# A change to a kernel

A Trainium2 kernel in raw Bass. Each change is traced through the code before it is run; then its result is given, and at the end why.

## The inputs

From the reference program:

~~~python
D_MODEL = 1024
BATCH = 1
SEQ = 512
DEPTH = 2
HEAD_DIM = 64
H_A = D_MODEL // HEAD_DIM
KV_A = 4
G_A = H_A // KV_A
WINDOW_A = 128
BLOCK_A = 128
H_B = D_MODEL // HEAD_DIM
DILATED_GROUPS = ((128, 1), (512, 4), (2048, 16))
N_GROUPS_B = len(DILATED_GROUPS)
BLOCK_B = 64
D_FF = -(-8 * D_MODEL // (3 * 256)) * 256
RMS_EPS = 1e-6
NEG = -1e30
DEPTH_2 = 1
CTX_LEN = 256
GRID_W = 64
H_M = 8
D_HM = 64
W_M = H_M * D_HM
H_R = 8
D_HR = 64
W_R = H_R * D_HR
MIX_W = W_M + W_R
W_LORA = 64
A_LORA = 64
G_LORA = 128
CONV_K = 3
CONV_CH = 2 * W_M + 3 * W_R
SECTION_WIDTHS = (W_M, W_M, W_R, W_R, W_R, W_M, W_M, 4 * H_M, W_LORA, W_LORA, A_LORA, G_LORA)
IN_COLS = sum(SECTION_WIDTHS)
SPLIT_POINTS = tuple(int(v) for v in np.cumsum(SECTION_WIDTHS)[:-1])
CHUNK = 64
N_GROUPS = 4
E_PER_GROUP = 8
N_EXPERTS = N_GROUPS * E_PER_GROUP
TOP_K_IN_GROUP = 2
D_EXPERT = 512
MOE_BLOCK = 256
ALPHA = (2.0 * DEPTH_2) ** 0.25
BETA = (8.0 * DEPTH_2) ** -0.25
DECAY_SCALE = math.exp(-0.5)
def setup_inputs(seed=0):
    out = dict(first_inputs(seed))
    for name, value in second_inputs(seed + 1).items():
        if name != "x":
            out[name + "_2"] = value
    return out
def setup_inputs(seed=0):
    import zlib
    import numpy as np
    out = dict(_drawn_inputs(seed))
    spreads = {}
    factors = {'norm_mix': 3.337,
     'sink_a': 21.344,
     'ctx_2': 3.955,
     'c_ctx_2': 3.542,
     'm_bias_i_2': 14.157,
     'm_bias_f_2': 2.698,
     'm_norm_w_2': 4.641,
     'r_kk_2': 138.409,
     'r_ka_2': 3.158,
     'r_norm_w_2': 4.119,
     'r_norm_b_2': 19.394,
     'ln2_b_2': 2.823,
     'rt_g_b_2': 19.681,
     'rt_e_b_2': 14.563}
    for name, (base, spread) in spreads.items():
        noise = np.random.default_rng([zlib.crc32(name.encode()), seed]).standard_normal(out[name].shape)
        drawn = base * np.exp(spread * noise) if base else spread * noise
        out[name] = jnp.asarray(drawn.astype(out[name].dtype))
    for name, factor in factors.items():
        out[name] = (out[name] * factor).astype(out[name].dtype)
    return out
~~~

## The kernel

This version passes the check below. Parts that the changes do not touch are left out, as marked.

~~~python
from contextlib import ExitStack
import numpy as np
import concourse.bass as bass
from concourse import mybir
F32 = mybir.dt.float32
F32R = mybir.dt.float32r
U32 = mybir.dt.uint32
ALU = mybir.AluOpType
ACT = mybir.ActivationFunctionType
AX = mybir.AxisListType
P = 128
D = 1024
DC = D // P
# ... lines 14 to 19 left out
BLOCKS = 16
UNIT = BLOCKS * P
RING = 4
EPS = 1e-6
FAR = 1e33
U_QKV_A = 12 * DC // BLOCKS
U_OUT = DC * DC // BLOCKS
U_GATE_UP = FC
# ... lines 28 to 33 stand in the diff
        self.hi_ready, self.lo_ready = hi_ready, lo_ready
        self.at, self.split, self.whole_units = 0, 0, 0
    def arrived(self, pe, j, i):
        n = self.at + i
        pe.wait_ge(self.loaded[n % RING], 16 * (j + (n // RING + 1)))
        return self.ring[n % RING]
    def write_hi(self, act, j, i):
        n = self.at + i
        act.wait_ge(self.loaded[n % RING], 16 * (j + (n // RING + 1)))
        if n >= 2:
            act.wait_ge(self.used, j * RING + (n - 1))
        act.copy(self.hi[n % 2][:, :], self.ring[n % RING][:, :]).then_inc(self.hi_ready, 1)
    def write_lo(self, pool, j, i):
        n = self.at + i
        pool.wait_ge(self.hi_ready, j * RING + (self.split_at(n) + 1))
        pool.tensor_tensor(self.lo[n % RING][:, :], self.ring[n % RING][:, :],
                           self.hi[n % 2][:, :].bitcast(F32), ALU.subtract).then_inc(self.lo_ready, 1)
# ... lines 51 to 59 left out
    def load(self, sp, n):
        sp.dma_start(self.ring[n % RING][:, :], self.stream[n]).then_inc(self.loaded[n % RING], 16)
    def feed(self, sp, units, ahead=RING, first=0):
# ... lines 63 to 77 left out
def over(eng, count, step, body, least=2):
    whole = count // step if count // step >= least else 0
    if whole:
        with eng.Fori(0, whole) as j:
# ... lines 82 to 89 left out
class Core:
    def __init__(self, nc):
        self.nc, self.retired = nc, []
    def semaphores(self, name, names):
        fresh = [self.nc.alloc_semaphore(f"{name}_{n}") for n in names]
        if self.retired:
            self.nc.clear_and_free_semaphores(self.retired)
        self.retired = fresh
        return fresh
class Normed:
    NAMES = ("h_hi_ready", "h_lo_ready", "summed", "mean_ready", "root_ready", "rstd_ready", "turned", "columns_ready")
    def __init__(self, ctx, nc, c, x, h, gain, name, columns=0, fresh=False):
        self.c, self.x, self.h, self.gain, self.columns, self.fresh = c, x, h, gain, columns, fresh
        self.squares = ctx.enter_context(nc.sbuf_tensor(f"{name}_squares", [P, 2, T], F32)) if fresh else None
    def names(self):
        return self.NAMES + (Squares.NAMES if self.fresh else ())
    def use(self, semaphores):
        n = len(self.NAMES)
        (self.h_hi_ready, self.h_lo_ready, self.summed, self.mean_ready, self.root_ready, self.rstd_ready, self.turned,
         self.columns_ready) = semaphores[:n]
        if self.fresh:
            self.sq = Squares(self.c, self.x, self.squares, semaphores[n:n + 2])
        return semaphores[len(self.names()):]
# ... lines 113 to 135 stand in the diff
        dve.wait_ge(self.rstd_ready, 1)
        if self.columns:
            dve.wait_ge(self.turned, 1)
            for n in range(self.columns):
                col = c.bank[6 + n].rearrange("p (t i) -> p t i", i=P)[:, :, 0]
                dve.tensor_copy(c.rstd_columns[:, n, :], col).then_inc(self.columns_ready, 1)
            dve.wait_ge(self.columns_ready, self.columns)
    def mean(self, dve):
        dve.wait_ge(self.summed, 1)
        dve.tensor_scalar(self.c.rstd[:, :], self.c.bank[5], 1.0 / D, EPS, ALU.mult, ALU.add).then_inc(self.mean_ready, 1)
    def tensor(self, pe):
        if self.fresh:
            pe.wait_ge(self.sq.added, DC)
        pe.matmul(self.c.bank[5], self.c.ones[:, :], self.c.squares[:, :], start=True, stop=True).then_inc(self.summed, 1)
    def turn(self, pe):
        pe.wait_ge(self.rstd_ready, 1)
        for n in range(self.columns):
            for t in range(TT):
                tokens = self.c.rstd[:, t * P:(t + 1) * P] if n == 0 else self.c.rstd[:, :].rearrange("p (i r) -> p r i", r=4)[:, t, :]
                m = pe.transpose(self.c.bank[6 + n][:, t * P:(t + 1) * P], tokens, self.c.ident[:, :])
        m.then_inc(self.turned, 1)
class Squares:
    NAMES = ("squared", "added_up")
# ... lines 159 to 161 left out
    def square(self, act, k):
        if k >= 2:
            act.wait_ge(self.added, k - 1)
        act.activation(self.tmp[:, k % 2, :], self.x[:, k, :], ACT.Square).then_inc(self.squared, 1)
    def add(self, dve, k):
        dve.wait_ge(self.squared, k + 1)
        total = self.c.squares[:, :]
        if k == 0:
            dve.tensor_copy(total, self.tmp[:, 0, :]).then_inc(self.added, 1)
        else:
            dve.wait_ge(self.added, k)
            dve.tensor_tensor(total, total, self.tmp[:, k % 2, :], ALU.add).then_inc(self.added, 1)
def ffn_stage(nc, c, w, h, x, gain, name, next_gain=None, ahead=1):
    with ExitStack() as ctx:
        def sb(n, shape, dt=F32):
            return ctx.enter_context(nc.sbuf_tensor(f"{name}_{n}", shape, dt))
        hidden = sb("hidden_hi", [P, FC, T], F32R), sb("hidden_lo", [P, FC, T], F32R)
        silu, whole = sb("silu", [P, 2, T]), sb("whole", [P, 2, T])
        normed, squares_of = Normed(ctx, nc, c, x, h, gain, name), sb("squares", [P, 2, T])
        zsum = sb("zsum", [P, T]) if next_gain is not None else None
        squares, added_up, gated, up_ready, z_added, sums_done, *rest = c.semaphores(
            name, ("squared", "added_up", "gated", "up_ready", "z_added", "sums_done") + normed.names() + ("gate_done", "silu_ready", "whole_ready", "hidden_hi_ready",
                   "hidden_ready", "down_done", "added"))
        sq = Squares(c, x, squares_of, (squares, added_up))
        gate_done, silu_ready, whole_ready, hidden_hi_ready, hidden_ready, down_done, added = normed.use(rest)
        bank = c.bank
        units = U_GATE_UP + U_DOWN
        with nc.Block() as block:
# ... lines 190 to 193 left out
            def _(pool):
                over(pool, units - w.split + ahead, RING, lambda j, i: w.write_lo(pool, j, w.split + i))
            @block.tensor
            def _(pe):
                def gate_up(first, j, i):
# ... lines 199 to 201 left out
                    for half in range(2):
                        for k in range(DC):
                            b = (half * DC + k) * P
                            if first + i == 0 and half == 0:
                                pe.wait_ge(normed.h_lo_ready, k + 1)
# ... lines 207 to 209 left out
                normed.tensor(pe)
# ... lines 211 to 213 left out
                pe.wait_ge(normed.mean_ready, 1)
# ... lines 215 to 230 left out
                if next_gain is not None:
                    pe.wait_ge(z_added, DC)
                    pe.matmul(bank[7], c.ones[:, :], zsum[:, :], start=True, stop=True).then_inc(sums_done, 1)
                    pe.wait_ge(sq.added, DC)
                    pe.matmul(bank[6], c.ones[:, :], c.squares[:, :], start=True, stop=True).then_inc(sums_done, 1)
            @block.scalar
            def _(act):
                for k in range(DC):
                    normed.scalar(act, k)
                w.write_hi(act, 0, 1)
                normed.root(act)
                def one(j, i):
                    act.wait_ge(gated, j * RING + (i + 1))
                    act.activation(silu[:, i % 2, :], silu[:, i % 2, :], ACT.Silu).then_inc(silu_ready, 1)
                    w.write_hi(act, j, i + 2)
# ... lines 246 to 249 left out
                for m_ in range(DC):
                    until = min(units + ahead, FC + (FC * (m_ + 1) - 1) // BLOCKS + 2)
                    for n in range(at, until):
                        w.write_hi(act, 0, n)
                    at = until
                    act.wait_ge(added, m_ + 1)
                    sq.square(act, m_)
            @block.vector
            def _(dve):
                normed.vector(dve)
# ... lines 260 to 271 left out
                for m_ in range(DC):
# ... lines 273 to 277 left out
                    if next_gain is not None:
                        col = c.cols[:, next_gain + m_:next_gain + m_ + 1]
                        dve.wait_ge(added, m_ + 1)
                        if m_ == 0:
                            dve.tensor_scalar(zsum[:, :], x[:, 0, :], col, None, ALU.mult).then_inc(z_added, 1)
# ... lines 283 to 290 left out
class ContextNorm:
    NAMES = ("ctx_summed", "ctx_mean_ready", "ctx_centered", "ctx_squared", "ctx_square_summed", "ctx_var_ready", "ctx_root_ready",
# ... lines 293 to 332 left out
    def square(self, act):
        for k in range(DC):
            act.wait_ge(self.centered, k + 1)
            act.activation(self.squares[:, k, :], self.src[:, k, :], ACT.Square).then_inc(self.squared, 1)
# ... lines 337 to 349 left out
def out_stage(nc, c, w, o, parts, x, name, kept=None, context=None):
    BANKS = 7 if context else 8
    with ExitStack() as ctx:
        chunk_done, added, o_hi_ready, o_ready, x_back, squared, added_up, *more = c.semaphores(
            name, ("chunk_done", "added", "o_hi_ready", "o_ready", "x_back", "squared", "added_up") + (ContextNorm.NAMES if context else ()))
        sq = Squares(c, x, ctx.enter_context(nc.sbuf_tensor(f"{name}_squares", [P, 2, T], F32)), (squared, added_up))
        bank = c.bank
        if context:
            context.use(more)
        with nc.Block() as block:
# ... lines 360 to 372 left out
            def _(pool):
                for n in range(w.split, U_OUT + 1):
                    w.write_lo(pool, 0, n)
            @block.scalar
            def _(act):
                for k in range(DC):
                    act.copy(parts[0][:, k, :], o[:, k, :]).then_inc(o_hi_ready, 1)
                w.write_hi(act, 0, 1)
                if context:
                    context.square(act)
                w.write_hi(act, 0, 2)
                w.write_hi(act, 0, 3)
                for m_ in range(DC):
# ... lines 386 to 389 left out
                    if m_ == 4:
                        w.write_hi(act, 0, U_OUT)
                    act.wait_ge(added, m_ + 1)
                    sq.square(act, m_)
# ... lines 394 to 412 left out
            def _(dve):
# ... lines 414 to 420 left out
                for m_ in range(DC):
# ... lines 422 to 426 left out
                    if m_ >= 1:
                        sq.add(dve, m_ - 1)
# ... lines 429 to 432 left out
                sq.add(dve, DC - 1)
    w.end(U_OUT, 1)
def project_a_stage(nc, c, w, h, x, gain, q, k_, v, scale, constants):
    KVC = 2
    bank = c.bank
    with ExitStack() as ctx:
        normed = Normed(ctx, nc, c, x, h, gain, "proj_a", columns=1, fresh=True)
        fresh = c.semaphores("proj_a", normed.names() + ("chunk_done", "copied", "v_done", "v_copied", "scale_loaded",
                                                        "constants_loaded"))
        chunk_done, copied, v_done, v_copied, scale_loaded, constants_loaded = normed.use(fresh)
        with nc.Block() as block:
            @block.sync
            def _(sp):
                sp.dma_start(scale[0], scale[1]).then_inc(scale_loaded, 16)
                for to, of in constants:
                    sp.dma_start(to, of).then_inc(constants_loaded, 16)
                w.feed(sp, U_QKV_A)
# ... lines 450 to 465 stand in the diff
                    for k in range(DC):
                        if m_ == 0:
                            pe.wait_ge(normed.h_lo_ready, k + 1)
                        b = (m_ % 2 * DC + k) * P
                        m = product(pe, bank[m_ % 4][:, :], [part[:, b:b + P] for part in unit], [part[:, k, :] for part in h],
                                    k == 0, k == DC - 1)
                    m.then_inc((chunk_done, w.used)[m_ % 2], 1)
                unit = w.parts(pe, 0, U_QKV_A - 1)
                pe.wait_ge(normed.columns_ready, 1)
                for t in range(TT):
                    for k in range(DC):
                        m = product(pe, bank[4 + t][:, 0:2 * P], [part[:, k, t * P:(t + 1) * P] for part in h],
                                    [part[:, 2 * k * P:2 * (k + 1) * P] for part in unit], k == 0, k == DC - 1)
                    m.then_inc(v_done if t < TT - 1 else w.used, 1)
# ... lines 480 to 495 stand in the diff
                        dve.wait_ge(chunk_done, m_ // 2 + 1)
                    else:
                        dve.wait_ge(w.used, w.at + m_ // 2 + 1)
                    if m_ < DC:
                        dve.scalar_tensor_tensor(out=q[:, m_, :], in0=bank[m_ % 4][:, :], scalar=scale[0][:, m_:m_ + 1], in1=c.rstd[:, :],
                                                 op0=ALU.mult, op1=ALU.mult).then_inc(copied, 1)
                    else:
                        dve.tensor_tensor(k_[:, m_ - DC, :], bank[m_ % 4][:, :], c.rstd[:, :], ALU.mult).then_inc(copied, 1)
                for t in range(TT):
                    if t < TT - 1:
                        dve.wait_ge(v_done, t + 1)
                    else:
                        dve.wait_ge(w.used, w.at + U_QKV_A)
                    dve.tensor_scalar(v[:, t, :], bank[4 + t][:, 0:2 * P], c.rstd_columns[:, 0, t:t + 1], None, ALU.mult).then_inc(v_copied, 1)
    w.end(U_QKV_A)
ADA_TILES = 4
ADA_WIDE = P // ADA_TILES
class Modulation:
    NAMES = ("cleared", "spread_ready", "pick_ready", "rows_turned", "strips_added", "mod_ready", "mod1_ready")
    def __init__(self, ctx, nc, c, w, cond, bias, mod, mod1):
        def sb(n, shape):
            return ctx.enter_context(nc.sbuf_tensor(f"ada_{n}", shape, F32))
# ... lines 518 to 545 left out
    def prepare(self, dve):
        dve.memset(self.spread[:, :, :], 0.0).then_inc(self.cleared, 1)
        dve.tensor_reduce(self.pick[:, :], self.c.ident[:, :].rearrange("p (n q) -> p q n", q=ADA_WIDE), AX.X, ALU.add).then_inc(self.pick_ready, 1)
# ... lines 549 to 561 left out
def attention_stage(nc, c, w, items, name, sink, project=None, modulation=None):
# ... lines 563 to 568 left out
    with ExitStack() as ctx:
        def sb(n, shape):
            return ctx.enter_context(nc.sbuf_tensor(f"{name}_{n}", shape, F32))
# ... lines 572 to 574 left out
        (scores_done, biased, negtop_ready, sink_shifted, prob_ready, sunk_ready, total_ready, rden_ready, prob_scaled,
         turned, probT_ready, out_done, out_copied, pair_chunk_done, pair_chunk_copied, *more) = c.semaphores(name, (
             "scores_done", "biased", "negtop_ready", "sink_shifted", "prob_ready", "sunk_ready", "total_ready",
             "rden_ready", "prob_scaled", "turned", "probT_ready", "out_done", "out_copied", "pair_chunk_done",
# ... lines 579 to 599 left out
        with nc.Block() as block:
# ... lines 601 to 608 left out
            if project:
                @block.gpsimd
                def _(pool):
                    for n in range(w.split, project.units + 1):
                        w.write_lo(pool, 0, n)
            if modulation:
                @block.gpsimd
                def _(pool):
                    w.write_lo(pool, 0, U_ADA)
            @block.tensor
            def _(pe):
# ... lines 620 to 629 left out
                def transposes(i, half):
# ... lines 631 to 637 left out
                    m.then_inc(turned, 1)
# ... lines 639 to 679 left out
            def _(dve):
# ... lines 681 to 700 left out
                for i in range(N + LAG + 1):
                    if i < N:
                        it = items[i]
                        dve.wait_ge(scores_done, i + 1)
                        if i >= SB:
                            dve.wait_ge(turned, 2 * (i - SB) + 2)
# ... lines 707 to 728 left out
            def _(act):
# ... lines 730 to 733 left out
                for i in range(N + LAG):
# ... lines 735 to 748 left out
                    if i >= LAG:
# ... lines 750 to 752 left out
                        for half in HALVES:
                            act.wait_ge(turned, 2 * (i - LAG) + half + 1)
# ... lines 755 to 773 left out
def attention_b_items(qk, v, dist, o):
    items = []
    for m in range(DC):
        heads = [2 * m, 2 * m + 1]
        rows = [slice(half * DH, (half + 1) * DH) for half in range(2)]
        cols = [slice(h * DH, (h + 1) * DH) for h in heads]
# ... lines 780 to 790 left out
class ProjectB:
# ... lines 792 to 794 left out
    def copy(self, eng, w, pair, j, done, copied):
        n = pair * self.chunks + j
        if n % 2 == 0:
            eng.wait_ge(done, n // 2 + 1)
        else:
            eng.wait_ge(w.used, w.at + n // 2 + 1)
# ... lines 801 to 804 left out
        if j % 2 == 0:
            eng.scalar_tensor_tensor(out=dst, in0=src, scalar=self.scale[:, pair:pair + 1], in1=rstd, op0=ALU.mult, op1=ALU.mult).then_inc(copied, 1)
        else:
            eng.tensor_tensor(dst, src, rstd, ALU.mult).then_inc(copied, 1)
def values_b_stage(nc, c, w, h, x, gain, v, dist, constants):
    with ExitStack() as ctx:
        normed = Normed(ctx, nc, c, x, h, gain, "v_b", columns=2)
        whole_dist = ctx.enter_context(nc.sbuf_tensor("whole_dist", [P, TT, T + 2 * P], F32))
        copied_act, copied_dve, dist_loaded, dist_ready, constants_loaded = normed.use(c.semaphores(
            "v_b", normed.names() + ("copied_act", "copied_dve", "dist_loaded", "dist_ready", "constants_loaded")))
        def columns(n, t):
            return c.rstd_columns[:, min(n // 2, 1), t:t + 1]
        with nc.Block() as block:
# ... lines 818 to 829 left out
            def _(pe):
                normed.tensor(pe)
                for n in range(6):
                    g = n // 2
                    if n == 1:
                        normed.turn(pe)
                        pe.wait_ge(normed.columns_ready, 2)
# ... lines 837 to 839 left out
                    for k in range(DC):
                        if k % 4 == 0:
                            unit = w.parts(pe, 0, 2 * n + k // 4)
                        if n == 0:
                            pe.wait_ge(normed.h_lo_ready, k + 1)
# ... lines 845 to 852 left out
            def _(act):
# ... lines 854 to 857 left out
                for n in range(6):
# ... lines 859 to 861 left out
                    if n == 0:
                        act.wait_ge(normed.columns_ready, 2)
                    act.wait_ge(w.used, w.at + 2 * n + 2)
                    for t in range(2):
                        act.activation(v[:, n // 2, t, n % 2 * T:(n % 2 + 1) * T], c.bank[n % 2 * 4 + t][:, :], ACT.Copy,
                                       scale=columns(n, t)).then_inc(copied_act, 1)
# ... lines 868 to 881 left out
NH = 8
CTX = 256
TA = CTX + T
# ... lines 885 to 887 left out
CONV_CHUNKS = 5 * MC
# ... lines 889 to 902 left out
class Entry:
    NAMES = ("zeroed", "mean_ready", "floor_ready", "power_ready", "power_root_ready", "x_scale_ready", "centered", "squared", "square_summed",
# ... lines 905 to 907 left out
        self.z, self.sq = room[:, 0:DC, :], room[:, DC:DC + 2, :]
# ... lines 909 to 914 left out
    def load(self, sp):
        for to, of in self.loads:
            sp.dma_start(to, of).then_inc(self.loaded, 16)
# ... lines 918 to 923 left out
    def tensor(self, pe):
        for k in range(DC):
            pe.wait_ge(self.squared, k + 1)
            pe.matmul(self.c.bank[4], self.c.ones[:, :], self.sq[:, k % 2, :], start=(k == 0), stop=(k == DC - 1)).then_inc(self.square_summed, 1)
    def scalar(self, act):
        for k in range(DC):
# ... lines 930 to 932 left out
            act.activation(self.sq[:, k % 2, :], self.z[:, k, :], ACT.Square).then_inc(self.squared, 1)
# ... lines 934 to 942 left out
    def vector(self, dve):
        c = self.c
        dve.tensor_scalar(self.mean, c.bank[7], 1.0 / D, None, ALU.mult).then_inc(self.mean_ready, 1)
        dve.wait_ge(self.mean_ready, 1)
        for k in range(DC):
            dve.scalar_tensor_tensor(out=self.z[:, k, :], in0=self.x[:, k, :], scalar=self.gain(k), in1=self.mean, op0=ALU.mult,
                                     op1=ALU.subtract).then_inc(self.centered, 1)
        dve.tensor_scalar(self.floor, c.bank[6], LN_EPS / D, LN_EPS * EPS, ALU.mult, ALU.add).then_inc(self.floor_ready, 1)
        dve.tensor_scalar(self.x_scale, c.bank[6], 1.0 / D, EPS, ALU.mult, ALU.add).then_inc(self.power_ready, 1)
        for grid, seq in self.pads:
            dve.memset(grid[:, :, :], 0.0).then_inc(self.zeroed, 1)
            dve.memset(seq[:, :], 0.0).then_inc(self.zeroed, 1)
        dve.wait_ge(self.floor_ready, 1)
        dve.wait_ge(self.square_summed, DC)
        dve.scalar_tensor_tensor(out=self.z_scale, in0=c.bank[4], scalar=1.0 / D, in1=self.floor, op0=ALU.mult, op1=ALU.add).then_inc(self.var_ready, 1)
        dve.wait_ge(self.var_root_ready, 1)
        dve.reciprocal(self.z_scale, self.z_scale).then_inc(self.scale_ready, 1)
        dve.wait_ge(self.scale_ready, 1)
        dve.wait_ge(self.centered, DC)
        def low(k):
            dve.wait_ge(self.h_hi_ready, k + 1)
            dve.tensor_tensor(self.h[1][k][:, CTX:TA], self.z[:, k, :], self.h[0][k][:, CTX:TA].bitcast(F32), ALU.subtract).then_inc(self.h_lo_ready, 1)
        for k in range(DC):
            dve.tensor_tensor(self.z[:, k, :], self.z[:, k, :], self.z_scale, ALU.mult).then_inc(self.scaled, 1)
            if k >= 2:
                low(k - 2)
        low(DC - 2)
        low(DC - 1)
        dve.wait_ge(self.power_root_ready, 1)
        dve.reciprocal(self.x_scale, self.x_scale).then_inc(self.x_scale_ready, 1)
        dve.wait_ge(self.x_scale_ready, 1)
        for k in range(DC):
            dve.scalar_tensor_tensor(out=self.x[:, k, :], in0=self.x[:, k, :], scalar=self.gain(k), in1=self.x_scale, op0=ALU.mult,
                                     op1=ALU.mult).then_inc(self.x_ready, 1)
# ... lines 977 to 979 left out
def chain_of(eng, sem):
    count = [0]
    def step(ins, wait=True):
        ins.then_inc(sem, 1)
        count[0] += 1
        if wait:
            eng.wait_ge(sem, count[0])
# ... lines 987 to 989 left out
class Gates:
# ... lines 991 to 997 left out
    def use(self, semaphores):
        (self.dve_step, self.neg_ready, self.exp_ready, self.ln_ready, self.pre_ready, self.post_ready, self.turned, self.cleared) = semaphores
    def vector(self, dve):
        R = slice(0, GR)
        u, g, small = self.u, self.g, self.small
        low, m, b, reset = (x[R, :] for x in (self.low, self.m, self.b, self.reset))
        def tiles(x):
            return x.rearrange("p (j t) -> p j t", t=P)
        step = chain_of(dve, self.dve_step)
        dve.memset(g.bm[:, :], 0.0).then_inc(self.cleared, 1)
        dve.memset(g.inter[:, :], 0.0).then_inc(self.cleared, 1)
        dve.wait_ge(self.cleared, 2)
        step(dve.memset(reset, 1.0))
        step(dve.memset(self.reset[0:32, 0:TA:P], 0.0))
        step(dve.memset(self.reset[32:GR, P - 1:TA:P], 0.0))
        step(dve.tensor_scalar(low, u.lf[R, :], 0.0, None, ALU.min))
        dve.scalar_tensor_tensor(out=b, in0=low, scalar=2.0, in1=u.lf[R, :], op0=ALU.mult, op1=ALU.subtract).then_inc(self.neg_ready, 1)
        dve.wait_ge(self.ln_ready, 1)
        step(dve.tensor_tensor(low, low, b, ALU.subtract))
        for side, rev in ((slice(0, 32), False), (slice(32, GR), True)):
            if not rev:
                step(dve.tensor_tensor_scan(self.m[side, :], self.low[side, :], u.li[side, :], 0.0, ALU.add, ALU.max))
                step(dve.tensor_tensor_scan(self.b[side, :], self.reset[side, :], self.low[side, :], 0.0, ALU.mult, ALU.add))
            else:
                for lo, hi, init in ((0, CTX, 0.0), (CTX, TA, self.m[side, 0:1])):
                    def back(x):
                        return x[side, lo:hi][:, ::-1]
                    step(dve.tensor_tensor_scan(back(self.m), back(self.low), back(u.li), init, ALU.add, ALU.max))
                    step(dve.tensor_tensor_scan(back(self.b), back(self.reset), back(self.low), 0.0, ALU.mult, ALU.add))
        step(dve.tensor_tensor(low, u.li[R, :], b, ALU.subtract))
        step(dve.tensor_tensor(b, b, m, ALU.subtract))
        step(dve.memset(small[:, :, :], 0.0))
        for d in range(2):
            side = slice(SIDE[d], SIDE[d] + 8)
            end = 0 if d else P - 1
            step(dve.tensor_copy(small[side, 1, :], g.bm[side, end:TA:P]))
            for before, tile in zip(ORDER[d], ORDER[d][1:]):
                at = before * P + end
                step(dve.tensor_copy(small[side, 0, tile:tile + 1], self.m[side, at:at + 1]))
        step(dve.tensor_tensor(tiles(g.inter[R, :]), tiles(b), small[:, 0, :].unsqueeze(2).broadcast_to([GR, TAT, P]), ALU.add))
        step(dve.tensor_tensor(tiles(reset), tiles(low), small[:, 1, :].unsqueeze(2).broadcast_to([GR, TAT, P]), ALU.add))
        dve.tensor_scalar(m, m, -1.0, None, ALU.mult).then_inc(self.pre_ready, 1)
# ... lines 1040 to 1049 left out
    def tensor(self, pe, c):
        pe.wait_ge(self.post_ready, 3)
        pe.wait_ge(self.pre_ready, 1)
        for n in range(3 * TAT):
            a, t = n // TAT, n % TAT
            pe.matmul(c.bank[6 + n // 9][:, n % 9 * GR:(n % 9 + 1) * GR], self.g.rows[a][0:GR, t * P:(t + 1) * P],
                      c.ident[0:GR, 0:GR], start=True, stop=True).then_inc(self.turned, 1)
def project_in_stage(nc, c, w, h, u, pads, entry, gates, constants):
# ... lines 1058 to 1070 left out
    def complete(eng, n):
        if ends[n]:
            eng.wait_ge(w.used, w.at + chunk_of[n] // 2 + 1)
        else:
            eng.wait_ge(chunk_done, sum(not e for e in ends[:n + 1]))
# ... lines 1076 to 1079 left out
    with nc.Block() as block:
# ... lines 1081 to 1170 left out
        def _(dve):
            entry.vector(dve)
            for m in range(CONV_CHUNKS):
# ... lines 1174 to 1178 left out
                def weight(dy, dx):
                    col = COLS["conv"] + (3 * dy + dx) * CONV_CHUNKS + m
# ... lines 1181 to 1236 left out
def mlstm_stage(nc, c, u, g, hsum):
    with ExitStack() as ctx:
        def sb(n, shape):
            return ctx.enter_context(nc.sbuf_tensor(f"ml_{n}", shape, F32))
# ... lines 1241 to 1399 left out
def rwkv_prepare_stage(nc, c, u, r, f):
    N = 2 * MC
    RB = 2
    with ExitStack() as ctx:
        def sb(n, shape):
            return ctx.enter_context(nc.sbuf_tensor(f"rp_{n}", shape, F32))
# ... lines 1406 to 1414 left out
        sq = early[:, 0:2 * TA].rearrange("p (i t) -> p i t", t=TA)
# ... lines 1416 to 1427 left out
        col = lambda name, m: c.cols[:, COLS[name] + m:COLS[name] + m + 1]
# ... lines 1429 to 1677 left out
def rwkv_stage(nc, c, r, f, masks, hsum, mixed, mo, room):
    with ExitStack() as ctx:
        def sb(n, shape, dt=F32):
            return ctx.enter_context(nc.sbuf_tensor(f"rw_{n}", shape, dt))
# ... lines 1682 to 1691 left out
        sq, st = base[0][:, :, :].rearrange("p h e -> p (h e)"), sb("st", [P, TT, 4, NH])
# ... lines 1693 to 1695 left out
        fresh = c.semaphores("rw", [f"{n}{d}" for n in names for d in both] + ["norm_step", "var_ready", "root_ready", "normed", "turned", "mixed", "masks_loaded",
# ... lines 1697 to 1701 left out
        norm_step, var_ready, root_ready, normed, turned, mixed_ready, masks_loaded, x_taken = fresh[2 * len(names):]
# ... lines 1703 to 2106 left out
class HeadNorm:
    NAMES = ("hn_heads_ready", "hn_summed", "hn_centered", "hn_squared", "hn_square_summed", "hn_var_ready", "hn_root_ready", "hn_rstd_ready",
             "hn_gain_ready", "hn_spread", "hn_shift_ready", "hn_scaled", "hn_gained", "hn_mixed_ready", "x_back")
    EARLY = 5
    def __init__(self, ctx, nc, c, mixed, g, bonus):
        self.c, self.g, self.bonus = c, g, bonus
        self.y = [mixed[:, MC + m, :] for m in range(MC)]
        self.sq, self.gain = (ctx.enter_context(nc.sbuf_tensor(f"hn_{n}", [P, MC, T], F32)) for n in ("sq", "gain"))
        self.rstd = ctx.enter_context(nc.sbuf_tensor("hn_rstd", [P, T], F32))
        self.heads = ctx.enter_context(nc.sbuf_tensor("hn_heads", [P, MC, P], F32))
# ... lines 2117 to 2121 left out
    def col(self, name, m):
# ... lines 2123 to 2138 left out
    def vector(self, dve):
        c = self.c
        for m in range(MC):
            dve.wait_ge(self.summed, m + 1)
            dve.scalar_tensor_tensor(out=self.y[m], in0=c.bank[6 + m % 2], scalar=-1.0 / DH, in1=self.y[m], op0=ALU.mult, op1=ALU.add).then_inc(self.centered, 1)
        dve.tensor_copy(self.heads.rearrange("p m (a q) -> p (m a) q", a=2),
                        c.ident[:, 0:P:16].unsqueeze(2).broadcast_to([P, 2 * MC, DH])).then_inc(self.heads_ready, 1)
        dve.wait_ge(self.square_summed, MC)
        dve.tensor_scalar(self.rstd[:, :], c.bank[5], 1.0 / DH, GN_EPS, ALU.mult, ALU.add).then_inc(self.var_ready, 1)
        for m in range(MC - 2):
            self.shift(dve, m)
        dve.wait_ge(self.root_ready, 1)
        dve.reciprocal(self.rstd[:, :], self.rstd[:, :]).then_inc(self.rstd_ready, 1)
        for m in range(MC - 2, MC):
            self.shift(dve, m)
        dve.wait_ge(self.centered, MC)
        for m in range(MC):
            dve.wait_ge(self.spread, m + 1)
            dve.tensor_tensor(self.y[m], self.y[m], c.bank[6 + m % 2], ALU.mult).then_inc(self.scaled, 1)
            dve.wait_ge(self.scaled, m + 1)
            dve.wait_ge(self.gain_ready, m + 1)
            dve.tensor_tensor(self.y[m], self.y[m], self.gain[:, m, :], ALU.mult).then_inc(self.gained, 1)
            dve.wait_ge(self.gained, m + 1)
            dve.wait_ge(self.shift_ready, m + 1)
            dve.tensor_tensor(self.y[m], self.y[m], self.bonus[:, m, :], ALU.add).then_inc(self.mixed_ready, 1)
# ... lines 2164 to 2174 left out
class Norm:
    NAMES = ("summed", "centered", "squared", "square_summed", "var_ready", "root_ready", "rstd_ready", "scaled", "placed")
# ... lines 2177 to 2184 left out
    def sum_chunk(self, pe, k):
        pe.matmul(self.sums, self.c.ones[:, :], self.src[:, k, :], start=(k == 0), stop=(k == DC - 1)).then_inc(self.summed, 1)
    def sum_squares(self, pe):
        for k in range(DC):
            pe.wait_ge(self.squared, k + 1)
            pe.matmul(self.squares, self.c.ones[:, :], self.tmp[:, k % 2, :], start=(k == 0), stop=(k == DC - 1)).then_inc(self.square_summed, 1)
# ... lines 2191 to 2201 left out
    def vector(self, dve):
        dve.wait_ge(self.summed, DC)
        for k in range(DC):
            dve.scalar_tensor_tensor(out=self.mid[:, k, :], in0=self.sums, scalar=-1.0 / D, in1=self.src[:, k, :], op0=ALU.mult,
                                     op1=ALU.add).then_inc(self.centered, 1)
        dve.wait_ge(self.square_summed, DC)
        dve.tensor_scalar(self.rstd, self.squares, 1.0 / D, LN_EPS, ALU.mult, ALU.add).then_inc(self.var_ready, 1)
        dve.wait_ge(self.root_ready, 1)
        dve.reciprocal(self.rstd, self.rstd).then_inc(self.rstd_ready, 1)
        dve.wait_ge(self.rstd_ready, 1)
        dve.wait_ge(self.centered, DC)
        for k in range(DC):
            dve.tensor_tensor(self.mid[:, k, :], self.mid[:, k, :], self.rstd, ALU.mult).then_inc(self.scaled, 1)
NOBODY = 1 << 20
def route_stage(nc, c, w, o, x, kept, g, bonus, gate, first, second, h, consts, loads, route, tokens):
    NR = E_GROUPS + EXPERTS
    rt, rt_bias, iota, earlier, pairs = consts
    with ExitStack() as ctx:
        def sb(n, shape, dt=F32):
            return ctx.enter_context(nc.sbuf_tensor(f"rt_{n}", shape, dt))
# ... lines 2222 to 2231 left out
        fresh = c.semaphores("route", [f"first_{n}" for n in Norm.NAMES] + [f"second_{n}" for n in Norm.NAMES] + list(HeadNorm.NAMES) + [
# ... lines 2233 to 2236 left out
        before, total = c.bank[0][:, 0:TT * EXPERTS], c.bank[0][:, 256:256 + EXPERTS]
        logits, small, SLOTS_AT = c.bank[4][0:NR, :], c.bank[5][:, 0:TT * NR], c.bank[1][:, 0:2 * P]
        TURN = c.wide[1], c.wide[3]
        with nc.Block() as block:
# ... lines 2241 to 2253 left out
            def _(pe):
# ... lines 2255 to 2296 left out
                for t in range(TT):
# ... lines 2298 to 2301 left out
                    mm.then_inc(turned, 1)
# ... lines 2303 to 2402 left out
            def _(act):
# ... lines 2404 to 2411 left out
                for t in range(TT):
# ... lines 2413 to 2415 left out
                    act.wait_ge(turned, t + 1)
# ... lines 2417 to 2422 left out
def experts_stage(nc, c, w, route, tokens, pair_rows):
    ALL = U_EXPERT * EXPERTS
    base = w.at
    with ExitStack() as ctx:
        def sb(n, shape, dt=F32):
            return ctx.enter_context(nc.sbuf_tensor(f"ex_{n}", shape, dt))
# ... lines 2429 to 2633 left out
def tail_stage(nc, c, route, pair_rows, x, gate, scale, shift, out):
    with ExitStack() as ctx:
        def sb(n, shape):
            return ctx.enter_context(nc.sbuf_tensor(f"tail_{n}", shape, F32))
        both, squares, rstd = sb("both", [P, TT, 2, D]), sb("squares", [P, 2, T]), sb("rstd", [P, T])
        norm = Norm(c, x, x, x, scale, shift, c.bank[0], c.bank[1], squares, rstd[:, :])
        fresh = norm.use(c.semaphores("tail", [f"norm_{n}" for n in Norm.NAMES] + [f"loaded{t}" for t in range(TT)] + [
            "grown", "scaled", "summed", "turned", "added", "stored"]))
        loaded, (grown, scaled, summed, turned, added, stored) = fresh[:TT], fresh[TT:]
        with nc.Block() as block:
# ... lines 2644 to 2658 left out
            def _(dve):
# ... lines 2660 to 2665 left out
                for k in range(DC):
                    dve.wait_ge(turned, k + 1)
# ... lines 2668 to 2672 left out
            def _(pe):
                for t in range(TT):
                    pe.wait_ge(summed, t + 1)
                    for k in range(DC):
                        mm = pe.transpose(c.bank[k][:, t * P:(t + 1) * P], both[:, t, 0, k * P:(k + 1) * P], c.ident[:, :])
                        if t == TT - 1:
                            mm.then_inc(turned, 1)
# ... lines 2680 to 2684 left out
def load_stage(nc, pairs, name):
    done = nc.alloc_semaphore(name)
# ... lines 2687 to 2694 left out
def second_block(nc, c, w, a, x, mod, mod1, ctx_parts, out, upto, dump):
    with ExitStack() as block_ctx:
        def sb(n, shape, dt=F32):
            return block_ctx.enter_context(nc.sbuf_tensor(n, shape, dt))
        c.same = sb("same", [P, P])
        col = lambda name: (lambda k: c.cols[:, COLS[name] + k:COLS[name] + k + 1])
# ... lines 2701 to 2709 left out
        with ExitStack() as mixer_ctx:
            def sm(n, shape, dt=F32):
                return mixer_ctx.enter_context(nc.sbuf_tensor(n, shape, dt))
# ... lines 2713 to 2725 left out
            with ExitStack() as in_ctx:
                def si(n, shape, dt=F32):
                    return in_ctx.enter_context(nc.sbuf_tensor(n, shape, dt))
# ... lines 2729 to 2731 left out
                with ExitStack() as m_ctx:
                    def smm(n, shape, dt=F32):
                        return m_ctx.enter_context(nc.sbuf_tensor(n, shape, dt))
# ... lines 2735 to 2739 left out
                    with ExitStack() as p_ctx:
                        def sp_(n, shape, dt=F32):
                            return p_ctx.enter_context(nc.sbuf_tensor(n, shape, dt))
# ... lines 2743 to 2762 left out
                    g.cols = smm("gate_cols", [P, 3 * TAT, GR])
# ... lines 2764 to 2774 left out
            with ExitStack() as r_ctx:
                masks = Bag()
                masks.pair = r_ctx.enter_context(nc.sbuf_tensor("pair_mask", [P, 2, 4 * P], F32))
                masks.level = r_ctx.enter_context(nc.sbuf_tensor("level_mask", [P, 2, LEVELS - 1, DH], U32))
                masks.ident = r_ctx.enter_context(nc.sbuf_tensor("half_ident", [P, DH], F32))
                masks.loads = [(masks.ident[:, :], a["half_ident"]), (masks.level[:, :, :, :], a["level_mask"]), (masks.pair[:, :, :], a["pair_mask"])]
# ... lines 2781 to 2786 left out
            first = Norm(c, x, x, x, col("ln1_g"), col("ln1_b"), c.bank[0], c.bank[1], squares, rstd[:, 0, :])
# ... lines 2788 to 2794 left out
        tail_stage(nc, c, route, pair_rows, x, at(5), col("ln2_g"), col("ln2_b"), out)
COLS = {}
def columns(names):
# ... lines 2798 to 2802 left out
N_COLS = columns([("norm_mix0", DC), ("norm_mix1", DC), ("norm_ffn0", DC), ("norm_ffn1", DC), ("norm_final", DC),
                  ("conv", 9 * CONV_CHUNKS), ("r_w0", 2 * MC), ("r_a0", MC), ("r_kk", MC), ("r_ka", MC), ("r_bonus", MC),
                  ("m_norm_w", MC), ("r_norm_w", MC), ("r_norm_b", MC), ("ln1_g", DC), ("ln1_b", DC), ("ln2_g", DC), ("ln2_b", DC)])
def first_block(nc, c, w, a, x, mod, mod1, ctx_parts, upto, dump):
    with ExitStack() as first:
        h = tuple(first.enter_context(nc.sbuf_tensor(n, [P, DC, T], F32R)) for n in ("h_hi", "h_lo"))
        w.hi = [first.enter_context(nc.sbuf_tensor(f"unit_hi{i}", [P, UNIT], F32R)) for i in range(2)]
        c.rstd, c.squares = (first.enter_context(nc.sbuf_tensor(n, [P, T], F32)) for n in ("rstd", "squares"))
        c.rstd_columns = first.enter_context(nc.sbuf_tensor("rstd_columns", [P, 2, TT], F32))
        with ExitStack() as layer:
            def sl(n, shape):
                return layer.enter_context(nc.sbuf_tensor(n, shape, F32))
# ... lines 2815 to 2832 left out
        with ExitStack() as layer:
            def sl(n, shape, dt=F32):
                return layer.enter_context(nc.sbuf_tensor(n, shape, dt))
# ... lines 2836 to 2849 left out
def program(nc, a, out, upto=99, dump=None):
    with ExitStack() as ctx:
        def sb(n, shape, dt=F32):
            return ctx.enter_context(nc.sbuf_tensor(n, shape, dt))
# ... lines 2854 to 2861 left out
        c.bank = [c.wide[i // 2][:, i % 2 * 512:(i % 2 + 1) * 512] for i in range(8)]
        c.ident = sb("ident", [P, P])
        c.ones = sb("ones", [P, P])
        c.cols = sb("cols", [P, N_COLS])
        c.x_at = -(-nc.sbuf_base // 32) * 32
        x = sb("x", [P, DC, T])
        units = a["weights"].shape[0]
# ... lines 2869 to 2884 stand in the diff
        mod, mod1 = sb("mod", [P, 6 * DC, 2]), sb("mod1", [P, 6 * DC, 2])
        ctx_parts = [nc.dram_tensor(n, [P, DC, CTX], F32, kind="Internal").ap() for n in ("normed_ctx_hi", "normed_ctx_lo")]
        if not first_block(nc, c, w, a, x, mod, mod1, ctx_parts, upto, dump):
            return
        second_block(nc, c, w, a, x, mod, mod1, ctx_parts, out, upto, dump)
def blocks(wt):
    k, n = wt.shape
# ... lines 2892 to 2902 left out
def first_block_units(i):
# ... lines 2904 to 2917 left out
    for m in range(DC):
        cols = slice(m * P, (m + 1) * P)
        yield by_column_chunk(np.concatenate([b[:, g, s, cols] for g in range(3) for s in range(2)], 1))
# ... lines 2921 to 2962 left out
    before = [i[:, None] < i[None, :], i[:, None] > i[None, :]]
# ... lines 2964 to 2981 left out
def arrays_of(i):
# ... lines 2983 to 2986 left out
    cols = [i["norm_mix"][0], i["norm_mix"][1], i["norm_ffn"][0], i["norm_ffn"][1], i["norm_final"], of("conv_w"), of("r_w0"),
# ... lines 2988 to 2996 left out
    return {
# ... lines 2998 to 3002 left out
        "cols": np.ascontiguousarray(np.concatenate([feature_columns(v) for v in cols], 1)),
# ... lines 3004 to 3025 left out
~~~

## The check

Each version is built for the chip and then run in the instruction-level simulator with its race detector on. The run must end, and the outputs must be finite and agree with the reference within bounds. A version can fail by a data race, a semaphore race, a deadlock, NaN or inf, wrong values, a read of memory that it has not written, or a refusal by the build. The simulator fills memory that was never written with NaN and refuses most reads of bytes that still belong to an earlier tile. The race detector takes semaphore waits and drains, with what follows from them, as order. Queue order serves between TensorE's matmuls and transposes, except in the row-tile case below; on another engine it does not order a compute instruction's write after an earlier compute instruction's read, whatever the distance. It also counts as data races, when nothing orders them, two engines on one PSUM bank and 32-partition quadrant, reads included; two matmuls from different row tiles of one tiling mode into one bank and quadrant; and two Pool instructions in which different Q7 cores both read or both write the same 16 partitions, the cores being counted from each operand's start partition. A wait on an engine's compute instruction covers its earlier compute instructions. Most reads of SBUF or PSUM bytes last written under another tensor's name are refused, padding included.

## Change 1, to the kernel above

~~~diff
--- before.py
+++ after.py
@@ -28,6 +28,7 @@
 U_DOWN = FC * DC // BLOCKS
 U_V_B = 3 * DC * DC // BLOCKS
 U_QK_B = 3
+WARM_UP = 20
 class Weights:
     def __init__(self, ring, stream, loaded, used, hi_ready, lo_ready, units):
         self.ring, self.stream, self.loaded, self.used, self.units = ring, stream, loaded, used, units
@@ -113,23 +114,24 @@
     def gain_of(self, k):
         return self.c.cols[:, self.gain + k:self.gain + k + 1]
     def scalar(self, act, k):
+        if self.fresh:
+            act.wait_ge(self.c.x_loaded[k], 16)
         act.activation(self.h[0][:, k, :], self.x[:, k, :], ACT.Copy, scale=self.gain_of(k)).then_inc(self.h_hi_ready, 1)
-        if self.fresh:
-            self.sq.square(act, k)
     def root(self, act):
         act.wait_ge(self.mean_ready, 1)
         act.activation(self.c.rstd[:, :], self.c.rstd[:, :], ACT.Sqrt).then_inc(self.root_ready, 1)
-    def vector(self, dve):
+    def vector(self, dve, between=None):
         c = self.c
         for k in range(DC):
             dve.wait_ge(self.h_hi_ready, k + 1)
             dve.scalar_tensor_tensor(out=self.h[1][:, k, :], in0=self.x[:, k, :], scalar=self.gain_of(k), in1=self.h[0][:, k, :].bitcast(F32),
                                      op0=ALU.mult, op1=ALU.subtract).then_inc(self.h_lo_ready, 1)
-            if self.fresh:
-                self.sq.add(dve, k)
             if k == 6 and not self.fresh:
                 self.mean(dve)
         if self.fresh:
+            between(dve)
+            for k in range(DC):
+                self.sq.add(dve, k)
             self.mean(dve)
         dve.wait_ge(self.root_ready, 1)
         dve.reciprocal(c.rstd[:, :], c.rstd[:, :]).then_inc(self.rstd_ready, 1)
@@ -450,16 +452,19 @@
                 sp.wait_ge(constants_loaded, 16 * len(constants))
             @block.gpsimd
             def _(pool):
-                for n in range(U_QKV_A):
+                for n in range(2, U_QKV_A):
                     w.write_lo(pool, 0, n)
             @block.tensor
             def _(pe):
+                for n in range(WARM_UP):
+                    pe.matmul(bank[7][:, 0:P], c.ones[:, :], c.ones[:, :], start=True, stop=True)
                 for m_ in range(DC + KVC):
                     if m_ % 2 == 0:
                         unit = w.parts(pe, 0, m_ // 2)
-                    if m_ == 2:
+                    if m_ == 3:
                         normed.tensor(pe)
-                    if m_ == 4:
+                    if m_ == 5:
+                        pe.wait_ge(c.ident_loaded, 16)
                         normed.turn(pe)
                     if m_ >= 4:
                         pe.wait_ge(copied, m_ - 3)
@@ -480,16 +485,19 @@
             @block.scalar
             def _(act):
                 w.write_hi(act, 0, 0)
+                act.wait_ge(c.cols_loaded, 16)
                 for k in range(DC):
                     normed.scalar(act, k)
-                    if k == 1:
-                        w.write_hi(act, 0, 1)
+                w.write_hi(act, 0, 1)
+                for k in range(DC):
+                    normed.sq.square(act, k)
                 normed.root(act)
                 for n in range(2, U_QKV_A):
                     w.write_hi(act, 0, n)
             @block.vector
             def _(dve):
-                normed.vector(dve)
+                w.write_lo(dve, 0, 0)
+                normed.vector(dve, lambda eng: w.write_lo(eng, 0, 1))
                 dve.wait_ge(scale_loaded, 16)
                 for m_ in range(DC + KVC):
                     if m_ % 2 == 0:
@@ -2869,16 +2877,19 @@
         w = Weights(ring, a["weights"], [nc.alloc_semaphore(f"loaded{i}") for i in range(RING)],
                     nc.alloc_semaphore("used"), nc.alloc_semaphore("unit_hi_ready"), nc.alloc_semaphore("unit_lo_ready"), units)
         w.lo = lo
-        inputs = nc.alloc_semaphore("inputs_loaded")
+        c.x_loaded = [nc.alloc_semaphore(f"x_loaded{k}") for k in range(DC)]
+        c.cols_loaded, c.ident_loaded = nc.alloc_semaphore("cols_loaded"), nc.alloc_semaphore("ident_loaded")
         with nc.Block() as block:
             @block.sync
             def _(sp):
-                sp.dma_start(x[:, :, :], a["x"]).then_inc(inputs, 16)
-                sp.dma_start(c.cols[:, :], a["cols"]).then_inc(inputs, 16)
-                sp.dma_start(c.ident[:, :], a["ident"]).then_inc(inputs, 16)
-                for n in range(RING):
+                w.load(sp, 0)
+                sp.dma_start(c.cols[:, :], a["cols"]).then_inc(c.cols_loaded, 16)
+                for k in range(DC):
+                    sp.dma_start(x[:, k, :], a["x"][:, k, :]).then_inc(c.x_loaded[k], 16)
+                w.load(sp, 1)
+                sp.dma_start(c.ident[:, :], a["ident"]).then_inc(c.ident_loaded, 16)
+                for n in range(2, RING):
                     w.load(sp, n)
-                sp.wait_ge(inputs, 48)
             @block.vector
             def _(dve):
                 dve.memset(c.ones[:, :], 1.0)
~~~

### Trace

1. The diff, hunk by hunk.
 - `WARM_UP = 20` is a new constant.
 - `Normed.scalar`: a wait on `c.x_loaded[k]` when fresh; the square leaves.
 - `Normed.vector`: new argument `between`; the adds move behind all eight h_lo writes.
 - project_a Pool: `range(2, U_QKV_A)`, touching `lo`, `lo_ready`.
 - project_a PE: 20 matmuls into bank 7; `normed.tensor` at m_ 3 rather than 2; `normed.turn` at m_ 5 rather than 4, after a wait on `ident_loaded`.
 - project_a ACT: a wait on cols, eight scalars, `write_hi` 1, eight squares, root.
 - project_a DVE: `write_lo` 0 first, `write_lo` 1 through `between`.
 - program: ten input semaphores replace one; x arrives in eight DMAs; the final SP wait goes.

2. Fresh branches. Only project_a builds `Normed(..., fresh=True)`; ffn and values_b leave it False, so `between=None` is never called there and `c.x_loaded` is not waited on. `normed.sq` is set in `use` when fresh. These names resolve.

3. The removed `sp.wait_ge(inputs, 48)`: who reads x, cols and ident before they land? ACT waits `c.cols_loaded` 16 and `x_loaded[k]` 16 before `h[0][:, k]` is made. DVE reads x[:, k] and the gain column after `h_hi_ready` k+1, an increment of that ACT instruction. The squares are on ACT after all eight x waits. PE waits `ident_loaded` before the transposes. Each semaphore carries a single DMA, so 16 means fully landed, as the Trainium skill states for DMA completion counts. Ordered.

4. Warm-up: `pe.matmul(bank[7][:, 0:P], c.ones, c.ones, start=True, stop=True)`. Are the ones written? The memset is in the preceding Block, with no semaphore. The printed code shows that a Block's end orders DVE work: out_stage ends on `sq.add(dve, DC - 1)`, and the following ffn stage's non-fresh `tensor` reads `c.squares` with no wait. So ones is complete. Shape 128 by 128 floats fits one bank. Bank 7's other user in this stage is `bank[4 + t]` at t=3, also PE, starting with k == 0, and DVE reads it only after `used`. No engine reads bank 7 during the warm-up.

5. `write_lo` on DVE. For n=0 it waits on `hi_ready`, which ACT increments after waiting `loaded[0]` 16, so ring[0] and hi[0] are written. n=1 is alike. Output kind: DVE already writes F32R h_lo from an F32 input and a bitcast hi, and all operands are in SBUF. Legal.

6. `lo_ready` now has two incrementers. Could Pool's third increment arrive before DVE's second? Pool n=2 needs ACT's `write_hi` 2, which comes after `normed.root`, which waits `mean_ready`. DVE issues `mean` after `between`, and a wait on it covers its earlier instructions. So DVE's increments 1 and 2 precede Pool's 3. Pool n=4 rewrites lo[0] only after ACT waited `used` 3. No semaphore race here.

7. Squares by hand. ACT square 0 and 1 go freely; square 2 waits `added` 1. DVE by then has done eight h_lo writes (needing the eight scalars) and `write_lo` 1 (needing `write_hi` 1, which precedes the squares on ACT). Then add 0 waits squared 1, giving added 1; square 2 goes, and so on to square 7 (added 6) and add 7 (added 8). tmp is double buffered by k % 2 and each reuse waits for the add two back. No cycle.

8. PE, first trips.
 - m_=0: `parts` 0, h_lo_ready 1 to 8, bank 0, chunk_done 1.
 - m_=1: bank 1, used 1.
 - m_=2: `parts` 1 needs lo of unit 1, which DVE makes without needing PE; bank 2, chunk_done 2.
 - m_=3: `normed.tensor` waits added 8, writes bank 5, summed 1; then bank 3, used 2.
 The body of `parts` is left out, but nothing so far needs PE to be further on.

9. Meanwhile DVE `mean` waits summed 1, giving mean_ready 1; ACT `root` gives root_ready 1; DVE reciprocal gives rstd_ready 1. Then comes, inside `normed.vector`, `if self.columns: dve.wait_ge(self.turned, 1)`. Project_a has `columns=1`, so DVE stops there until PE has run `turn`. ACT goes on: `write_hi` 2 waits used 1, `write_hi` 3 waits used 2, and `write_hi` 4 waits used 3. Pool follows.

10. PE at m_=4: `parts` 2 can be met. `if m_ == 3` and `if m_ == 5` are both false. Next, `if m_ >= 4: pe.wait_ge(copied, m_ - 3)` waits copied 1. Who increments `copied`? Only the DVE loop `for m_ in range(DC + KVC)`, through `scalar_tensor_tensor(... q[:, 0, :] ...).then_inc(copied, 1)`. That loop is placed after `normed.vector(dve, ...)` returns, so it is behind `wait_ge(self.turned, 1)` on the same queue. `turned` is incremented only by the last transpose of `normed.turn`, which PE issues at m_=5, after the m_=4 wait.

11. Is there any escape? Could `copied` have a nonzero start or another source? It is a fresh semaphore of this stage, and both printed increments in the copy loop are DVE's. Could DVE skip the turned wait? `columns` is 1, and the diff leaves that branch alone. Could PE reach m_=5 otherwise? Its queue is in order and the wait blocks it. With the turn at m_ == 4, it stood ahead of the copied wait in the same trip; moved by one trip it stands behind it. The cycle is PE (copied 1) to DVE (turned 1) to PE.

12. Remaining place: the shift of `normed.tensor` from m_ 2 to 3 is harmless, since its result is not needed before that trip. Nine more semaphores live throughout; the total cannot be formed from the printed lines, though chip capacity is 256.

13. Weighing. Steps 3 to 7 give no race before the stall, and steps 8 to 11 give a stop on every schedule, in the first compute stage: PE waits for copied 1, DVE for turned 1, ACT then for used 3, with Pool and SP behind them. The semaphore total is a remote alternative. The forecast is a deadlock.

Verdict before the run: it deadlocks (chance of passing: 2 in 100).

### Result

The version deadlocked.

~~~text
DeadlockException: Deadlock detected!
simulate(): machine quiescent with 44 timeline(s) still parked — deadlock:
  core 0 I-100: parked on SemWait { wait: SyncWait { sync_type: semaphore, id: 104, ant_name: Some("used"), wait_mode: sem_ge_imm, wait_value: Some(3), wait_reg: None }, receive_overhead_ns: 0 }
  core 0 I-115: parked on SemWait { wait: SyncWait { sync_type: semaphore, id: 105, ant_name: Some("unit_hi_ready"), wait_mode: sem_ge_imm, wait_value: Some(5), wait_reg: None }, receive_overhead_ns: 35 }
  core 0 I-250: parked on SemWait { wait: SyncWait { sync_type: semaphore, id: 128, ant_name: Some("proj_a_copied"), wait_mode: sem_ge_imm, wait_value: Some(1), wait_reg: None }, receive_overhead_ns: 29 }
~~~

## Trying a fix

Steps 10 and 11 found this fault. The message's I-250, parked on `proj_a_copied` at 1, is PE's wait at m_ = 4; I-100 (`used` 3) and I-115 (`unit_hi_ready` 5) are ACT and Pool behind it. The turn has to precede that wait.

~~~diff
--- before.py
+++ after.py
@@ -464,5 +464,5 @@
                     if m_ == 3:
                         normed.tensor(pe)
-                    if m_ == 5:
+                    if m_ == 4:
                         pe.wait_ge(c.ident_loaded, 16)
                         normed.turn(pe)
~~~

At m_ = 4 the turn now needs only `ident_loaded` and rstd_ready 1, which follows from the sums issued at m_ = 3; turned 1 then frees DVE to give copied 1. Unit 2 needs only mean_ready and used 1, so `parts` does not block the turn. The patch adds no semaphore or space. The stall may have hidden a race over the split input loads or the shared `lo_ready`, but the printed waits order both; left-out readers are the remaining risk. Chance of passing: 90 in 100.

The patched version passed the check.

The run confirms that the patched version passes; it was not run on a chip. The patch cures the cycle and gives up the one-trip delay of the turn. DVE's `turned` wait, with the column copies behind it, could instead move into its copy loop. Unit 2 does not need "only mean_ready and used 1": `write_hi` also waits for `self.loaded[n % RING]`. I-100 should not have been read as ACT's. Its number comes before Pool's I-115 and PE's I-250, and the scalar block is written after both, so it is more likely SP's wait in `feed`, whose body is left out. ACT's wait for `used` 3 follows from `write_hi` 4, but none of the printed lines of the message can be assigned to it with certainty.

## Why change 1 failed

The deciding rule comes from the code: each queue stops at its own unmet wait, so a step behind that wait cannot supply what the other engine needs first. In the passing kernel the turn stood at `m_ == 4`, ahead of the copied wait in the same trip. A chip would hang too, since the Trainium skill on debugging hangs lists unsatisfiable semaphore waits as a cause; not run.

The trace in hindsight. The forecast was right. Steps 9 to 11 decided it, and they hold. Step 8 rested on the left-out body of `parts`, and step 4 took the order at a Block's end from out_stage and the ffn stage. The patched version leaves the warm-up matmuls, the split input semaphores, the two DVE `write_lo` calls and the later `normed.tensor` unchanged, and it passed, so the simulator accepts them together; on a chip they are not run. The semaphore total doubted in step 12 (nine more) did not stop the build. No second fault showed.

To carry over. When a producer step on one engine moves to a later loop trip, check every wait it now stands behind, and whether the engine that meets that wait is itself first waiting for the moved step.
